# A change to a kernel

A Trainium2 kernel in raw Bass. Each change is traced through the code before it is run; then its result is given, and at the end why.

## The inputs

From the reference program:

~~~python
D_MODEL = 1024
BATCH = 1
SEQ = 1024
DEPTH = 1
HEAD_DIM = 64
ROPE_THETA = 10000.0
NORM_EPS = 1e-6
NEG_INF = -1e30
BIG = 1e4
NSA_HEADS = 8
NSA_KV_HEADS = 2
NSA_GROUP = NSA_HEADS // NSA_KV_HEADS
CMP_BLOCK = 32
CMP_STRIDE = 16
CMP_HIDDEN = 256
SLC_BLOCK = 64
SLC_TOPN = 8
SLC_LOCAL = 2
WINDOW = 512
NSA_QCHUNK = 64
DSA_HEADS = 8
IDX_HEADS = 4
IDX_DIM = 64
DSA_TOPK_MAX = 256
DSA_QCHUNK = 128
D_FF = -(-8 * D_MODEL // (3 * 256)) * 256
IN_SPLIT = (
    NSA_HEADS * HEAD_DIM,
    NSA_KV_HEADS * HEAD_DIM,
    NSA_KV_HEADS * HEAD_DIM,
    NSA_KV_HEADS * HEAD_DIM,
    NSA_KV_HEADS * HEAD_DIM,
    NSA_KV_HEADS * HEAD_DIM,
    NSA_KV_HEADS * HEAD_DIM,
    3 * NSA_HEADS,
    DSA_HEADS * HEAD_DIM,
    HEAD_DIM,
    HEAD_DIM,
    IDX_HEADS * IDX_DIM,
    IDX_DIM,
    IDX_HEADS,
    2 * D_MODEL,
)
D_IN = sum(IN_SPLIT)
kernel_name = 'hybrid_nsa_dsa_gated_block'
_drawn_inputs = setup_inputs
def setup_inputs(seed: int = 0) -> dict:
    key = jax.random.key(seed)
    ks = jax.random.split(key, 17)
    f32 = jnp.float32
    def w(k, shape, fan_in):
        return jax.random.normal(k, shape, f32) * fan_in ** -0.5
    def gain(k, shape):
        return 1.0 + 0.05 * jax.random.normal(k, shape, f32)
    return {
        'x': jax.random.normal(ks[0], (BATCH, SEQ, D_MODEL), f32),
        'norm_mix': gain(ks[1], (DEPTH, D_MODEL)),
        'w_in': w(ks[2], (DEPTH, D_MODEL, D_IN), D_MODEL),
        'cmp_pos_k': 0.1 * jax.random.normal(ks[3], (DEPTH, CMP_BLOCK, HEAD_DIM), f32),
        'cmp_w1_k': w(ks[4], (DEPTH, CMP_BLOCK * HEAD_DIM, CMP_HIDDEN), CMP_BLOCK * HEAD_DIM),
        'cmp_w2_k': w(ks[5], (DEPTH, CMP_HIDDEN, HEAD_DIM), CMP_HIDDEN),
        'cmp_pos_v': 0.1 * jax.random.normal(ks[6], (DEPTH, CMP_BLOCK, HEAD_DIM), f32),
        'cmp_w1_v': w(ks[7], (DEPTH, CMP_BLOCK * HEAD_DIM, CMP_HIDDEN), CMP_BLOCK * HEAD_DIM),
        'cmp_w2_v': w(ks[8], (DEPTH, CMP_HIDDEN, HEAD_DIM), CMP_HIDDEN),
        'w_branch_nsa': w(ks[9], (DEPTH, NSA_HEADS * HEAD_DIM, D_MODEL), NSA_HEADS * HEAD_DIM),
        'w_branch_dsa': w(ks[10], (DEPTH, DSA_HEADS * HEAD_DIM, D_MODEL), DSA_HEADS * HEAD_DIM),
        'w_out': w(ks[11], (DEPTH, D_MODEL, D_MODEL), D_MODEL),
        'norm_ffn': gain(ks[12], (DEPTH, D_MODEL)),
        'w_gate': w(ks[13], (DEPTH, D_MODEL, D_FF), D_MODEL),
        'w_up': w(ks[14], (DEPTH, D_MODEL, D_FF), D_MODEL),
        'w_down': w(ks[15], (DEPTH, D_FF, D_MODEL), D_FF),
        'norm_final': gain(ks[16], (D_MODEL,)),
    }
def setup_inputs(seed=0):
    import zlib
    import numpy as np
    out = dict(_drawn_inputs(seed))
    spreads = {}
    factors = {'norm_mix': 3.323, 'cmp_pos_k': 8.0, 'cmp_pos_v': 3.856, 'norm_ffn': 3.703}
    for name, (base, spread) in spreads.items():
        noise = np.random.default_rng([zlib.crc32(name.encode()), seed]).standard_normal(out[name].shape)
        drawn = base * np.exp(spread * noise) if base else spread * noise
        out[name] = __import__('jax').numpy.asarray(drawn.astype(out[name].dtype))
    for name, factor in factors.items():
        out[name] = (out[name] * factor).astype(out[name].dtype)
    return out
~~~

## The kernel

This version passes the check below. Parts that the changes do not touch are left out, as marked.

~~~python
from contextlib import ExitStack
import concourse.bass as bass
import numpy as np
from concourse import mybir
F32 = mybir.dt.float32
F32R = mybir.dt.float32r
BF16 = mybir.dt.bfloat16
I32 = mybir.dt.int32
ALU = mybir.AluOpType
ACT = mybir.ActivationFunctionType
X = mybir.AxisListType.X
P = 128
HD = 64
NEG = -1e30
BIG = 1e4
EPS = 1e-6
def nth(keys):
    return {k: n + 1 for n, k in enumerate(keys)}
def hybrid_block(nc, A, out, scratch):
    _, S, D = A["x"].shape
    FF = A["w_gate"].shape[2]
    NT, KT, FT = S // P, D // P, FF // P
    HALF, HT = S // 2, S // 2 // P
    H, KV, G = 8, 2, 4
# ... lines 25 to 31 left out
    HH = A["cmp_w1_k"].shape[2] // P
# ... lines 33 to 41 left out
    x_rows = A["x"][0].rearrange("(i p) d -> i p d", p=P)
    out_rows = out[0].rearrange("(i p) d -> i p d", p=P)
    w_in = A["w_in"][0].rearrange("(k p) c -> p k c", p=P)
    ctx = ExitStack()
    def sem(name):
        return ctx.enter_context(nc.semaphore(name))
    def sb(stack, name, shape, dt=F32):
        return stack.enter_context(nc.sbuf_tensor(name, shape, dt))
# ... lines 50 to 56 stand in the diff
    kbT = sb(mix, "kbT", [P, 2, S], F32R)
    v_b = sb(mix, "v_b", [P, NT, HD])
    v_slc = sb(mix, "v_slc", [P, NT, KV * HD])
    v_win = sb(mix, "v_win", [P, NT, KV * HD])
    nsa_gate = sb(mix, "nsa_gate", [P, NT, 3 * H])
# ... lines 62 to 74 left out
    one = ExitStack()
    xTh = sb(one, "xTh", [P, KT, S], F32R)
    xTl = sb(one, "xTl", [P, KT, S], F32R)
    RAW, RING = 2, 4
# ... lines 79 to 149 left out
    late = ExitStack()
    raw2, hi2, lo2 = ring_memory(late, "w2")
    hrow = sb(late, "h", [P, NT, D])
    with ExitStack() as s:
        sb(s, "skip_y", [P, 11008])
        mTh = sb(s, "mTh", [P, KT, S], F32R)
        mTl = sb(s, "mTl", [P, KT, S], F32R)
        gl = [sb(s, f"gates{n}", [P, 2, HALF]) for n in range(2)]
        ma = sb(s, "ma", [P, HALF])
        mb = sb(s, "mb", [P, HALF])
        mf = [sb(s, f"merged{n}", [P, HALF]) for n in range(2)]
# ... lines 161 to 166 stand in the diff
        sg = [sb(s, f"silu{n}", [P, HALF]) for n in range(2)]
        af = [sb(s, f"act{n}", [P, HALF]) for n in range(2)]
    hn = [sb(late, f"hn{n}", [P, D]) for n in range(2)]
    gain2 = sb(late, "gain2", [P, D])
    late.close()
# ... lines 172 to 178 stand in the diff
    NCH = len(items1)
    items1 += [[(w_in[:, :, o_gm + P * j:o_gm + P * (j + 1)], 0, KT, P)] for j in range(2 * KT)]
    wa = A["w_branch_nsa"][0].rearrange("(k p) c -> p k c", p=P)
    wb = A["w_branch_dsa"][0].rearrange("(k p) c -> p k c", p=P)
    wo = A["w_out"][0].rearrange("(k p) c -> p k c", p=P)
    wg = A["w_gate"][0].rearrange("(k p) c -> p k c", p=P)
    wu = A["w_up"][0].rearrange("(k p) c -> p k c", p=P)
    wd = A["w_down"][0].rearrange("(k p) c -> p k c", p=P)
# ... lines 187 to 189 left out
    for t in range(2):
        for f in range(FT):
            items2 += [[(w[:, :, P * f:P * (f + 1)], 0, KT, P)] for w in (wg, wu)]
        for n in range(2):
            items2 += [[(wd[:, 2 * a:2 * a + 2, 512 * n:512 * (n + 1)], 0, 2, 512)] for a in range(FT // 2)]
    Z_STEPS, G_STEPS = 8 * len(ORDER), 4 * KT
    free1 = [8 * (n // 4) + 7 if n < NCH else Z_STEPS + 2 * (n - NCH) + 1 for n in range(len(items1))]
    M_STEPS, O_STEPS, F_STEPS = 2 * KT, 2 * NT, FT
    free2 = [2 * j + 1 for j in range(KT)] + [M_STEPS + 8 * (n // 4) + 7 for n in range(8)]
    for t in range(2):
        at = M_STEPS + O_STEPS + 2 * F_STEPS * t
        free2 += [at + n // 2 for n in range(2 * FT)] + [at + FT + n for n in range(FT)]
    class Ring:
        def __init__(self, tag, items, free, raw, hi, lo):
# ... lines 204 to 206 left out
            self.hi_done, self.lo_done, self.freed = sem(f"{tag}_hi"), sem(f"{tag}_lo"), sem(f"{tag}_free")
# ... lines 208 to 211 left out
        def due(self, step, depth):
            return [n for n in range(depth, len(self.items)) if self.free[n - depth] == step]
        def used(self, n):
            parts = self.items[n]
            return parts[-1][1] + parts[-1][2] * parts[-1][3]
        def load(self, sp, n):
            if n >= RAW:
                sp.wait_ge(self.lo_done, n - RAW + 1)
# ... lines 220 to 222 left out
        def split_hi(self, act, n):
            act.wait_ge(self.raw_in[n % RAW], self.landed[n])
            if n >= RING:
                act.wait_ge(*self.gone[n - RING])
            u = self.used(n)
            nc.scalar.copy(self.hi[n % RING][:, 0:u], self.raw[n % RAW][:, 0:u]).then_inc(self.hi_done, 1)
        def split_lo(self, pool, n):
            pool.wait_ge(self.hi_done, n + 1)
            u = self.used(n)
            nc.gpsimd.tensor_tensor(self.lo[n % RING][:, 0:u], self.raw[n % RAW][:, 0:u],
                                    self.hi[n % RING][:, 0:u].bitcast(F32), ALU.subtract).then_inc(self.lo_done, 1)
        def parts(self, n, k):
            return tuple(x[n % RING][:, 0:self.used(n)].rearrange("p (k w) -> p k w", k=k)
                         for x in (self.hi, self.lo))
    w1 = Ring("w1", items1, free1, raw1, hi1, lo1)
    w2 = Ring("w2", items2, free2, raw2, hi2, lo2)
# ... lines 239 to 242 left out
    NA = 2 * NT
# ... lines 244 to 250 left out
    BR = {"slc": 0, "win": 1, "dsa": 2}
# ... lines 252 to 315 left out
    m_ps, m_done, mh_done, ml_done = sem("m_ps"), sem("m_done"), sem("mh"), sem("ml")
    xl_in = [sem(f"xl_in{n}") for n in range(2)]
    o_ps, h_done = sem("o_ps"), sem("h_done")
    gain_in = sem("gain_in")
    hq_done, hv_done, hd_done, hn_done = sem("hq"), sem("hv"), sem("hd"), sem("hn_done")
    ht_ps, hh_done, hl_done = sem("ht_ps"), sem("hh"), sem("hl")
    f_ps, sg_done, af_done, ah_done, al_done = sem("f_ps"), sem("sg"), sem("af"), sem("ah"), sem("al")
    d_ps, d_done, out_ready, stored = sem("d_ps"), sem("d_done"), sem("out_ready"), sem("stored")
# ... lines 324 to 332 left out
    w2.gone = [(m_ps, 2 * j + 2) for j in range(KT)]
# ... lines 334 to 344 left out
    def tok(i):
        return slice(P * i, P * (i + 1))
# ... lines 347 to 350 left out
    def windows(eng, n, done):
        for g in range(KV):
            src = kcvcT[HD * g:HD * (g + 1), n, :].rearrange("p (c s) -> p s c", s=CSTR)
            for u in range(2):
                for j in range(2):
                    last = eng.tensor_tensor(
# ... lines 357 to 372 left out
    def _(sp):
# ... lines 374 to 383 left out
        sp.dma_start(sinT[:], A["rope_sin"].rearrange("(i p) d -> p i d", p=P)).then_inc(table_in, 16)
# ... lines 385 to 413 left out
        sp.wait_ge(w1.lo_done, len(items1))
# ... lines 415 to 417 left out
        for n, kv in enumerate("kv"):
            sp.dma_start(w1c[n][:], A[f"cmp_w1_{kv}"][0].rearrange("(j p) c -> p j c", p=P)).then_inc(cw_in, 16)
            for r in range(2):
                sp.dma_start(w2c[n][:, :, r, :], A[f"cmp_w2_{kv}"][0].rearrange("(a p) d -> p a d", p=P))\
                    .then_inc(cw_in, 16)
                sp.dma_start(posc[n][HD * r:HD * (r + 1), :], A[f"cmp_pos_{kv}"][0].rearrange("j d -> d j"),
# ... lines 424 to 433 left out
            if k >= 2:
                sp.wait_ge(s_ps, 16 * (k - 1) if k <= NT + 1 else NU + 8 * (k - 1 - NT))
            sp.dma_start(qt[k % 2][:].rearrange("p h t -> p (h t)").bitcast(F32), qD[set_][i])\
                .then_inc(q_in[k % 2], 16)
        sp.wait_ge(pv_ps, len(units))
# ... lines 439 to 444 stand in the diff
            if m >= 2:
                sp.wait_ge(m_done, m - 1)
            j, half = m // 2, m % 2
            for b in range(2):
                sp.dma_start(gl[m % 2][:, b, :], gD[KT * b + j, :, HALF * half:HALF * (half + 1)])\
                    .then_inc(gl_in[m % 2], 16)
        sp.wait_ge(m_done, M_STEPS)
        for o in range(O_STEPS + 2):
            for n in w2.due(M_STEPS + o - 2, RAW + RING):
                w2.load(sp, n)
            if o >= O_STEPS:
                continue
            if o >= 2:
# ... lines 458 to 480 stand in the diff
        total = [0]
        def made(ins):
            ins.then_inc(consts, 1)
            total[0] += 1
            pool.wait_ge(consts, total[0])
        def select(ap, keep, fill, first, per_row, pattern):
            made(pool.affine_select(out=ap, in_=ap, compare_op=keep, fill=fill, base=first,
# ... lines 488 to 532 left out
        def block_bias(i):
# ... lines 534 to 540 left out
            for a in range(KV):
                last = nc.gpsimd.tensor_tensor(slcb[:, a, w - P:w], slcb[:, a, w - P:w], causal[:, S - P:S], ALU.add)
# ... lines 543 to 570 left out
    def _(act):
        a_ = nc.scalar
        for b in range(2):
            for i in range(HT * b, HT * (b + 1)):
# ... lines 575 to 577 left out
                a_.activation(blk[i % 2][:].rearrange("p b t -> p (b t)").bitcast(F32), xr[i % XR][:], ACT.Square,
                              accum_out=stat[:, 0, i:i + 1]).then_inc(sq_done, 1)
# ... lines 580 to 588 left out
        def z_evac(q):
            c, i = zsteps[q]
            ps = psA[:, q % 4, :]
# ... lines 592 to 625 left out
        def turned_out(q):
            c, i = zsteps[q]
            for g, n in enumerate(GROUPS[c]):
                k = turned[q, g]
                ps = psT[:, (NA + k - 1) % 4, :].rearrange("p (b t) -> p b t", b=4)
# ... lines 631 to 659 left out
        for v, (i, h) in enumerate(iunits):
            act.wait_ge(id_ps, v + 1)
            ps = psA2[:, v % 2, 0:P * (i + 1)]
# ... lines 663 to 665 left out
        for g in range(G_STEPS):
# ... lines 667 to 671 left out
            a_.activation(gst[g % 2][:], psA[:, g % 4, :], ACT.Sigmoid).then_inc(g_out, 1)
        act.wait_ge(g_ps, G_STEPS)
        for hh in range(HH):
            act.wait_ge(ch_ps, hh + 1)
            a_.activation(hid_k[:, hh, :], psA[:, hh, 0:P], ACT.Gelu_apprx_tanh).then_inc(ch_out, 1)
# ... lines 677 to 683 left out
        a_.copy(kcm[:, :, 0, :], psT[:, 0, 0:P].rearrange("p (g w) -> p g w", g=KV)).then_inc(ck_hi, 1)
        for u in range(STEPS6):
            i = cmp_tile(u - 1, C_TURN)
            if i is not None:
# ... lines 688 to 690 left out
                a_.copy(c_pT[:].rearrange("p a t -> p (a t)"), psT[:, g6["cp", i, 0] % 2, :]).then_inc(t_act, 1)
            if y_of(u - 1):
                key = ("y", *y_of(u - 1))
                act.wait_ge(t_ps, g6[key] + 1)
                a_.copy(yTh["dsa" if key[1] == "dsa" else "nsa"][:, :, tok(key[2])],
                        psT[:, g6[key] % 2, :].rearrange("p (k t) -> p k t", k=4)).then_inc(yh_done, 1)
            v = u - E_LAG
            a, i, h = at(v)
            if a:
# ... lines 700 to 704 left out
                a_.activation(p_sb[v % PR][:, 0:n], s_sb[v % 2][:, 0:n], ACT.Exp, scale=-1.0,
                              bias=nmax[:, BR[a], i, h:h + 1],
                              accum_out=psum_p[:, BR[a], i, h:h + 1]).then_inc(p_done, 1)
            v = u - T_LAG
            if at(v)[0]:
                evac_p(act, a_.copy, v, True)
            i = cmp_tile(u, C_EXP)
            if i is not None:
# ... lines 713 to 715 left out
                a_.activation(c_p[:], c_s[:], ACT.Exp, scale=HD ** -0.5).then_inc(ce_done, 1)
        for n in range(RING):
            w2.split_hi(act, n)
        for m in range(M_STEPS):
            for n in w2.due(m, RING):
                w2.split_hi(act, n)
# ... lines 722 to 743 stand in the diff
        def act_hi(fc):
            act.wait_ge(af_done, fc + 1)
# ... lines 746 to 754 stand in the diff
                fc = FT * t + f
                for n in w2.due(step + f, RING):
                    w2.split_hi(act, n)
                act.wait_ge(f_ps, fc + 1)
# ... lines 759 to 781 stand in the diff
            for n, ((ah, al), (bh, bl)) in enumerate(pairs):
                first, last = start and n == 0, stop and n == len(pairs) - 1
                pe.matmul(ps, ah, bh, start=first, stop=False)
                pe.matmul(ps, ah, bl, start=False, stop=False)
                mm = pe.matmul(ps, al, bh, start=False, stop=last)
            return mm
        def turn4(bank, blocks):
            for n, src in enumerate(blocks):
                mm = pe.transpose(bank[:, P * n:P * (n + 1)], src, ident[:])
            return mm
        pe.wait_ge(consts, 2)
        for n in range(NA):
# ... lines 794 to 797 left out
            turn4(psT[:, n % 4, :], [xs[i % 2][:, P * k:P * (k + 1)] for k in range(4 * g, 4 * g + 4)]).then_inc(xt_ps, 1)
        def z_step(q):
# ... lines 800 to 807 left out
            for a in range(KT // 2):
                n = 4 * (q // NT) + a
                if i == 0:
                    pe.wait_ge(w1.lo_done, n + 1)
                hi, lo = w1.parts(n, 2)
                mm = three(psA[:, q % 4, 0:width],
                           [((xTh[:, 2 * a + k, tok(i)], xTl[:, 2 * a + k, tok(i)]), (hi[:, k, :], lo[:, k, :]))
                            for k in range(2)], a == 0, a == KT // 2 - 1)
                if i == NT - 1 and a < KT // 2 - 1:
                    mm.then_inc(w1.freed, 1)
            mm.then_inc(z_ps, 1)
        def z_turn(q):
            c, i = zsteps[q]
            pe.wait_ge(bl_done, q + 1)
            for g, n in enumerate(GROUPS[c]):
# ... lines 823 to 828 left out
                turn4(psT[:, (NA + k - 1) % 4, :], src).then_inc(zt_ps, 1)
# ... lines 830 to 835 left out
        def scores(ps, q_, k_hi, k_lo, n):
            for c0, c1 in seg(n):
                pe.matmul(ps[:, c0:c1], q_, k_hi[:, c0:c1], start=True, stop=False)
                mm = pe.matmul(ps[:, c0:c1], q_, k_lo[:, c0:c1], start=False, stop=True)
# ... lines 840 to 848 left out
        for g in range(G_STEPS):
# ... lines 850 to 855 left out
            hi, lo = w1.parts(n, KT)
# ... lines 857 to 860 left out
        for n, done in ((0, cx_k), (1, cx_v)):
            pe.wait_ge(done, 8)
            for hh in range(HH):
                for j in range(JP):
                    mm = pe.matmul(psA[:, HH * n + hh, 0:P], w1c[n][:, j, P * hh:P * (hh + 1)],
# ... lines 866 to 869 left out
        for hh in range(HH):
            mm = pe.matmul(psT[:, 0, 0:P], w2c[0][:, hh, :, :].rearrange("p r d -> p (r d)"), hid_k[:, hh, :],
# ... lines 872 to 874 left out
        for g in range(KV):
            for hh in range(HH):
                mm = pe.matmul(psT[:, 1 + g, 0:HD], hid_v[:, hh, g, :, :].rearrange("p r w -> p (r w)"),
# ... lines 878 to 891 left out
        for u in range(STEPS6):
# ... lines 893 to 899 left out
            if a:
# ... lines 901 to 906 left out
                if a == "dsa":
                    k = NT + i
                    pe.wait_ge(q_in[k % 2], 16 * (k // 2 + 1))
                    mm = scores(psA2[:, u % 2, :], qt[k % 2][:, h, :], kbT[:, 0, cols], kbT[:, 1, cols], n)
                else:
# ... lines 912 to 914 left out
                    mm = scores(psA2[:, u % 2, :], qt[i % 2][:, h, :], kk[:, h // G, 0, cols], kk[:, h // G, 1, cols], n)
                mm.then_inc(s_ps, 1)
            v = u - V_LAG
            a, i, h = at(v)
            if a:
# ... lines 920 to 924 left out
                for k in range(n):
# ... lines 926 to 929 left out
                    mm = pe.matmul(bank[:, HD * h:HD * (h + 1)], pT[v % 2][:, k, :], val, start=(k == 0), stop=(k == n - 1))
                mm.then_inc(pv_ps, 1)
            i = cmp_tile(u, 0)
            if i is not None:
                pe.wait_ge(q_in[i % 2], 16 * (i // 2 + 1))
                bank = group(("cs", i, 0))
                for h in range(H):
                    ps, q_ = bank[:, HD * h:HD * (h + 1)], qt[i % 2][:, h, :]
                    pe.matmul(ps, q_, kcm[:, h // G, 0, :], start=True, stop=False)
                    mm = pe.matmul(ps, q_, kcm[:, h // G, 1, :], start=False, stop=True)
                mm.then_inc(t_ps, 1)
            i = cmp_tile(u, C_TURN)
            if i is not None:
                pe.wait_ge(cp_done, i + 1)
                turn4(group(("cp", i, 0)), [c_p[:, 2 * n:2 * n + 2, :].rearrange("p a w -> p (a w)") for n in range(4)])\
                    .then_inc(t_ps, 1)
            i = cmp_tile(u, C_OUT)
            if i is not None:
                pe.wait_ge(t_act, act_took["cp", i, 0])
                bank = group(("co", i, 0))
                for n in range(4):
                    mm = pe.matmul(bank[:, P * n:P * (n + 1)], c_pT[:, n, :], vbd[:, 2 * n // G, :], start=True, stop=True)
                mm.then_inc(t_ps, 1)
            if y_of(u):
# ... lines 954 to 956 left out
                turn4(group(("y", a, i)), [y[:, P * k:P * (k + 1)] for k in range(4)]).then_inc(t_ps, 1)
        pe.wait_ge(t_dve, len(dve_took))
        pe.wait_ge(s_done, len(units))
        for m in range(M_STEPS):
            j, half = m // 2, slice(HALF * (m % 2), HALF * (m % 2 + 1))
            pe.wait_ge(w2.lo_done, j + 1)
            if m >= 2:
                pe.wait_ge(m_done, m - 1)
            hi, lo = w2.parts(j, KT)
            for b, set_ in enumerate(("nsa", "dsa")):
                mm = three(psA[:, 2 * (m % 2) + b, :],
# ... lines 968 to 1006 stand in the diff
                    pe.wait_ge(w2.lo_done, item + 1)
                    hi, lo = w2.parts(item, KT)
                    mm = three(psA[:, 2 * (fc % 2) + b, :],
# ... lines 1010 to 1039 stand in the diff
        seq = [0]
        def signal(ins):
            ins.then_inc(dve_seq, 1)
            seq[0] += 1
            return seq[0]
# ... lines 1045 to 1048 left out
        def rstd(st, c):
            then(v_.reciprocal(st[:, 3, c], st[:, 2, c]))
            then(v_.tensor_tensor(st[:, 4, c], st[:, 3, c], st[:, 3, c], ALU.mult))
            then(v_.tensor_tensor(st[:, 4, c], st[:, 4, c], st[:, 1, c], ALU.mult))
            then(v_.tensor_scalar(st[:, 4, c], st[:, 4, c], -0.5, 1.5, ALU.mult, ALU.add))
            then(v_.tensor_tensor(st[:, 3, c], st[:, 3, c], st[:, 4, c], ALU.mult))
        def x_lo(i):
            for n in (2 * i, 2 * i + 1):
                g = n % 2
                dve.wait_ge(xh_done, n + 1)
                v_.tensor_tensor(xTl[:, 4 * g:4 * g + 4, tok(i)], psT[:, n % 4, :].rearrange("p (k t) -> p k t", k=4),
                                 xTh[:, 4 * g:4 * g + 4, tok(i)].bitcast(F32), ALU.subtract).then_inc(xl_done, 1)
        for b in range(2):
            c = slice(HT * b, HT * (b + 1))
            dve.wait_ge(sq_done, HT * (b + 1))
            v_.tensor_scalar(stat[:, 1, c], stat[:, 0, c], 1.0 / D, EPS, ALU.mult, ALU.add).then_inc(var_done, 1)
# ... lines 1065 to 1067 left out
            for i in range(HT * b, HT * (b + 1)):
                if i == 0:
                    dve.wait_ge(gain_in, 16)
                if i >= 2:
                    dve.wait_ge(xt_ps, 2 * (i - 1))
                v_.scalar_tensor_tensor(out=xs[i % 2][:], in0=xr[i % XR][:], scalar=stat[:, 3, i:i + 1], in1=gain1[:],
                                        op0=ALU.mult, op1=ALU.mult).then_inc(xs_done, 1)
# ... lines 1075 to 1077 left out
        def rope(q):
# ... lines 1079 to 1092 left out
            for col, n in ROPED[c]:
# ... lines 1094 to 1097 left out
                for lo_, hi_ in ((0, HD // 2), (HD // 2, 0)):
                    sin = sinT[:, i, lo_:lo_ + HD // 2].unsqueeze(1).to_broadcast([P, n, HD // 2])
                    last = v_.tensor_tensor(tmp[:, :, lo_:lo_ + HD // 2], src[:, :, hi_:hi_ + HD // 2], sin, ALU.mult)
            then(last)
            for col, n in ROPED[c]:
                w = n * HD
                last = v_.tensor_tensor(out_of(col, w), out_of(col, w), rot[:, col:col + w], ALU.add)
            last.then_inc(rope_done, 1)
        def block_lo(q):
# ... lines 1107 to 1110 left out
            for col, n, b in QBLK[c]:
                last = v_.tensor_tensor(t[:, b:b + n, HD:P], heads(r[:, col:col + n * HD], n),
                                        t[:, b:b + n, 0:HD].bitcast(F32), ALU.subtract)
            for col, b in KBLK[c]:
                last = v_.tensor_tensor(t[:, b + 1, :].rearrange("p (r d) -> p r d", r=2),
# ... lines 1116 to 1215 left out
        def block_ranks(i):
            dve.wait_ge(bs_done, i - TOPN // 2 + 1)
            for a in range(KV):
# ... lines 1219 to 1221 left out
                last = v_.tensor_tensor(cmp_b[:, a], other, own, ALU.is_equal)
            then(last)
            for a in range(KV):
                last = v_.tensor_tensor(cmp_b[:, a], cmp_b[:, a], lower[:], ALU.mult)
# ... lines 1226 to 1231 left out
        def unit_scores(u):
# ... lines 1233 to 1246 left out
            v_.tensor_tensor_reduce(out=s_sb[u % 2][:, 0:w], in0=psA2[:, u % 2, 0:w], in1=bias, scale=-(HD ** -0.5),
                                    scalar=3e38, op0=ALU.add, op1=ALU.min,
                                    accum_out=nmax[:, BR[a], i, h:h + 1]).then_inc(s_done, 1)
# ... lines 1250 to 1256 left out
        def scaled(a, i):
            ps = heads(psT[:, 2 + o6[a, i] % 2, :], H)
# ... lines 1259 to 1270 left out
        def cmp_out(i):
# ... lines 1272 to 1275 left out
            v_.tensor_tensor(heads(ya[(n - 1) % 2][:], H), heads(psT[:, g6["co", i, 0] % 2, :], H),
                             nsa_gate[:, i, 0:H].unsqueeze(2).to_broadcast([P, H, HD]), ALU.mult).then_inc(t_dve, 1)
        rowed, c_summed = {}, {}
        for u in range(STEPS6):
# ... lines 1280 to 1283 left out
            if y_of(u - 1):
# ... lines 1285 to 1287 left out
                v_.tensor_tensor(yTl[set_][:, :, tok(i)], psT[:, g6[key] % 2, :].rearrange("p (k t) -> p k t", k=4),
                                 yTh[set_][:, :, tok(i)].bitcast(F32), ALU.subtract).then_inc(t_dve, 1)
# ... lines 1290 to 1311 left out
        def merged_lo(m):
            j, half = m // 2, slice(HALF * (m % 2), HALF * (m % 2 + 1))
            dve.wait_ge(mh_done, m + 1)
            v_.tensor_tensor(mTl[:, j, half], mf[m % 2][:], mTh[:, j, half].bitcast(F32), ALU.subtract).then_inc(ml_done, 1)
        for m in range(M_STEPS):
            dve.wait_ge(m_ps, m + 1)
            dve.wait_ge(gl_in[m % 2], 32 * (m // 2 + 1))
            if m >= 1:
                dve.wait_ge(m_done, m)
            v_.tensor_tensor(ma[:], psA[:, 2 * (m % 2), :], gl[m % 2][:, 0, :], ALU.mult)
            then(v_.tensor_tensor(mb[:], psA[:, 2 * (m % 2) + 1, :], gl[m % 2][:, 1, :], ALU.mult))
            if m >= 2:
                dve.wait_ge(mh_done, m - 1)
                dve.wait_ge(ml_done, m - 1)
            v_.tensor_tensor(mf[m % 2][:], ma[:], mb[:], ALU.add).then_inc(m_done, 1)
# ... lines 1327 to 1389 stand in the diff
def rope_tables(seq):
    half = HD // 2
    freq = (10000.0 ** (-np.arange(half, dtype=np.float64) / half)).astype(np.float32)
    angle = np.arange(seq, dtype=np.float32)[:, None] * freq[None, :]
    cos, sin = np.cos(angle), np.sin(angle)
    return np.concatenate([cos, cos], 1), np.concatenate([-sin, sin], 1)
def kernel(**inputs):
# ... lines 1397 to 1403 left out
    A = {name: nc.dram_tensor(f"in_{name}_dram", a.shape, F32, kind="ExternalInput").ap() for name, a in arrays.items()}
    out = nc.dram_tensor("out_dram", (1, seq, d), F32, kind="ExternalOutput").ap()
    nt = seq // P
    scratch = {name: nc.dram_tensor(f"scratch_{name}", shape, F32, kind="Internal").ap() for name, shape in {
        "q_nsa": (nt, P, 8 * P), "q_dsa": (nt, P, 8 * P), "k_slc": (P, 4, seq), "k_win": (P, 4, seq),
        "gates": (2 * d // P, P, seq)}.items()}
    hybrid_block(nc, A, out, scratch)
    r = run_bass_kernel_spmd(nc, [feeds], core_ids=[0])
    return np.asarray(r.results[0]["out_dram"])
~~~

## The check

Each version is built for the chip and then run in the instruction-level simulator with its race detector on. The run must end, and the outputs must be finite and agree with the reference within bounds. A version can fail by a data race, a semaphore race, a deadlock, NaN or inf, wrong values, a read of memory that it has not written, or a refusal by the build. The simulator fills memory that was never written with NaN and refuses most reads of bytes that still belong to an earlier tile. The race detector takes semaphore waits and drains, with what follows from them, as order. Queue order serves between TensorE's matmuls and transposes, except in the row-tile case below; on another engine it does not order a compute instruction's write after an earlier compute instruction's read, whatever the distance. It also counts as data races, when nothing orders them, two engines on one PSUM bank and 32-partition quadrant, reads included; two matmuls from different row tiles of one tiling mode into one bank and quadrant; and two Pool instructions in which different Q7 cores both read or both write the same 16 partitions, the cores being counted from each operand's start partition. A wait on an engine's compute instruction covers its earlier compute instructions. Most reads of SBUF or PSUM bytes last written under another tensor's name are refused, padding included.

## Change 1, to the kernel above

~~~diff
--- before.py
+++ after.py
@@ -50,7 +50,7 @@
     base, mix = ExitStack(), ExitStack()
     ident = sb(base, "ident", [P, P])
     stat = sb(base, "stat", [P, 5, 8])
-    hstat = sb(base, "h_stat", [P, 4, 5, 4])
+    hstat = sb(base, "h_stat", [P, 2, 5, NT])
     causal = sb(mix, "causal_bias", [P, S], BF16)
     winb = sb(mix, "window_bias", [P, WIN + P], BF16)
     cmpb = sb(mix, "cmp_bias", [P, NT, 64])
@@ -161,6 +161,8 @@
         xl = [gl[n][:, 0, :] for n in range(2)]
     hTh = sb(late, "hTh", [P, KT, HALF], F32R)
     hTl = sb(late, "hTl", [P, KT, HALF], F32R)
+    with ExitStack() as s:
+        squares = sb(s, "squares", [P, D])
     aTh = sb(late, "aTh", [P, FT, HALF], F32R)
     aTl = sb(late, "aTl", [P, FT, HALF], F32R)
     with ExitStack() as s:
@@ -172,7 +174,9 @@
     base.close()
     psA = ctx.enter_context(nc.psum_tensor("psA", [P, 4, 512], F32))
     psT = ctx.enter_context(nc.psum_tensor("psT", [P, 4, 512], F32))
-    psA2 = psA[:].rearrange("p (a b) c -> p a (b c)", a=2)
+    psA2, psT2 = (ps[:].rearrange("p (a b) c -> p a (b c)", a=2) for ps in (psA, psT))
+    TURN_AT = [12, 13, 14, 14]
+    OUT_AT = 6
     def chunk_items(src, first, width):
         return [[(src[:, 2 * n:2 * n + 2, first:first + width], 0, 2, width)] for n in range(KT // 2)]
     items1 = sum((chunk_items(w_in, *COLS[c]) for c in ORDER), [])
@@ -439,6 +443,7 @@
         sp.wait_ge(t_dve, len(dve_took))
         for n in range(RAW + RING):
             w2.load(sp, n)
+        sp.dma_start(gain2[:], A["norm_ffn"][0:1, :].to_broadcast([P, D])).then_inc(gain_in, 16)
         for m in range(M_STEPS):
             for n in w2.due(m - 2, RAW + RING):
                 w2.load(sp, n)
@@ -458,23 +463,25 @@
                 sp.wait_ge(h_done, o - 1)
             n, i = o // NT, o % NT
             sp.dma_start(xl[o % 2], x_rows[i][:, 512 * n:512 * (n + 1)]).then_inc(xl_in[o % 2], 16)
-        sp.wait_ge(h_done, O_STEPS)
-        sp.dma_start(gain2[:], A["norm_ffn"][0:1, :].to_broadcast([P, D])).then_inc(gain_in, 16)
+        def store(i):
+            sp.wait_ge(out_ready, i + 1)
+            sp.dma_start(out_rows[i], hrow[:, i, :]).then_inc(stored, 16)
         for t in range(2):
             at_ = M_STEPS + O_STEPS + 2 * FT * t
             for f in range(FT):
                 for n in w2.due(at_ + f, RAW + RING):
                     w2.load(sp, n)
-            if t == 0:
-                sp.wait_ge(hn_done, 2 * HT)
-                sp.dma_start(gain2[:], A["norm_final"].rearrange("(a d) -> a d", a=1).to_broadcast([P, D]))\
-                    .then_inc(gain_in, 16)
+                if t == 1 and OUT_AT <= f - 1 < OUT_AT + HT:
+                    store(f - 1 - OUT_AT)
             for a in range(FT):
                 for n in w2.due(at_ + FT + a, RAW + RING):
                     w2.load(sp, n)
-            for b in range(HT):
-                sp.wait_ge(out_ready, HT * t + b + 1)
-                sp.dma_start(out_rows[HT * t + b], hrow[:, HT * t + b, :]).then_inc(stored, 16)
+                if t == 0 and a == FT // 2 - 1:
+                    sp.wait_ge(hn_done, NT)
+                    sp.dma_start(gain2[:], A["norm_final"].rearrange("(a d) -> a d", a=1).to_broadcast([P, D]))\
+                        .then_inc(gain_in, 16)
+        for i in range(HT, NT):
+            store(i)
         sp.wait_ge(stored, 16 * NT)
     @block.gpsimd
     def _(pool):
@@ -722,22 +729,19 @@
             act.wait_ge(m_done, m + 1)
             j, half = m // 2, m % 2
             a_.copy(mTh[:, j, HALF * half:HALF * (half + 1)], mf[m % 2][:]).then_inc(mh_done, 1)
-        for o in range(O_STEPS):
-            for n in w2.due(M_STEPS + o, RING):
-                w2.split_hi(act, n)
-        def norm_squares(r, t):
-            for b in range(HT):
-                if b >= 2:
-                    act.wait_ge(hq_done, HT * r + b - 1)
-                a_.activation(hn[b % 2][:], hrow[:, HT * t + b, :], ACT.Square, accum_out=hstat[:, r, 0, b:b + 1])\
-                    .then_inc(hq_done, 1)
-            act.wait_ge(hv_done, r + 1)
-            a_.activation(hstat[:, r, 2, :], hstat[:, r, 1, :], ACT.Sqrt).then_inc(hd_done, 1)
-        def turn_h(t):
-            for n in range(8 * t, 8 * t + 8):
-                b, g = n // 2 % HT, n % 2
+        def squared(r, i, scratch):
+            if r == 0 and i >= 1:
+                act.wait_ge(hq_done, i)
+            a_.activation(scratch, hrow[:, i, :], ACT.Square, accum_out=hstat[:, r, 0, i:i + 1]).then_inc(hq_done, 1)
+        def root(r, c, n):
+            act.wait_ge(hv_done, n)
+            a_.activation(hstat[:, r, 2, c], hstat[:, r, 1, c], ACT.Sqrt).then_inc(hd_done, 1)
+        def turned_h(i):
+            b = i % HT
+            for g in range(2):
+                n = 2 * i + g
                 act.wait_ge(ht_ps, n + 1)
-                if t and n == 8:
+                if n == 8:
                     act.wait_ge(f_ps, FT)
                 a_.copy(hTh[:, 4 * g:4 * g + 4, tok(b)], psT[:, n % 4, :].rearrange("p (k t) -> p k t", k=4))\
                     .then_inc(hh_done, 1)
@@ -746,9 +750,20 @@
             if fc >= FT:
                 act.wait_ge(d_ps, 8)
             a_.copy(aTh[:, fc % FT, :], af[fc % 2][:]).then_inc(ah_done, 1)
-        act.wait_ge(h_done, O_STEPS)
-        norm_squares(0, 0)
-        turn_h(0)
+        for o in range(O_STEPS):
+            for n in w2.due(M_STEPS + o - 1, RING):
+                w2.split_hi(act, n)
+            if o >= NT:
+                act.wait_ge(h_done, o + 1)
+                squared(0, o - NT, squares[:])
+            if o == O_STEPS - HT - 1:
+                root(0, slice(0, HT), 1)
+            for b in range(HT):
+                if o == TURN_AT[b] + 1:
+                    turned_h(b)
+        for n in w2.due(M_STEPS + O_STEPS - 1, RING):
+            w2.split_hi(act, n)
+        root(0, slice(HT, NT), 2)
         for t in range(2):
             step = M_STEPS + O_STEPS + 2 * FT * t
             for f in range(FT):
@@ -759,23 +774,28 @@
                 if fc >= 2:
                     act.wait_ge(af_done, fc - 1)
                 if f < 2:
-                    act.wait_ge(ht_ps, 16 if t else 8)
-                    act.wait_ge(hq_done, HT * (3 if t else 1))
+                    act.wait_ge(ht_ps, 2 * HT * (t + 1))
                 a_.activation(sg[fc % 2][:], psA[:, 2 * (fc % 2), :], ACT.Silu).then_inc(sg_done, 1)
                 if f >= 1:
                     act_hi(fc - 1)
+                if t == 1 and f < HT:
+                    if f == 0:
+                        act.wait_ge(d_done, 8)
+                    squared(1, f, psT2[:, f % 2, :])
+                if t == 1 and f == HT:
+                    root(1, slice(0, HT), 3)
             act_hi(FT * t + FT - 1)
-            if t == 0:
-                act.wait_ge(al_done, FT)
-                norm_squares(1, 1)
-                turn_h(1)
             for a in range(FT):
                 for n in w2.due(step + FT + a, RING):
                     w2.split_hi(act, n)
-            act.wait_ge(d_done, 8 * (t + 1))
-            if t == 1:
-                act.wait_ge(al_done, 2 * FT)
-            norm_squares(2 + t, t)
+                if t == 0 and a % 2 and a // 2 < HT:
+                    turned_h(HT + a // 2)
+        for b in range(HT):
+            act.wait_ge(d_done, 12 + b + 1)
+            if b >= 2:
+                act.wait_ge(hq_done, NT + HT + b - 1)
+            squared(1, HT + b, psA2[:, b % 2, :])
+            root(1, slice(HT + b, HT + b + 1), 4 + b)
     @block.tensor
     def _(pe):
         def three(ps, pairs, start=True, stop=True):
@@ -968,39 +988,47 @@
                            [((hi[:, 4 * b + k, :], lo[:, 4 * b + k, :]), (yTh[set_][:, k, half], yTl[set_][:, k, half]))
                             for k in range(4)])
             mm.then_inc(m_ps, 1)
-        pe.wait_ge(ml_done, M_STEPS)
-        pe.wait_ge(m_done, M_STEPS)
+        def turn_h(i):
+            pe.wait_ge(hn_done, i + 1)
+            for g in range(2):
+                n = 2 * i + g
+                if n >= 4:
+                    pe.wait_ge(hl_done, n - 3)
+                turn4(psT[:, n % 4, :], [hn[i % 2][:, P * k:P * (k + 1)] for k in range(4 * g, 4 * g + 4)])\
+                    .then_inc(ht_ps, 1)
         for o in range(O_STEPS):
             n, i = o // NT, o % NT
             if o >= 4:
                 pe.wait_ge(h_done, o - 3)
+            else:
+                pe.wait_ge(m_done, M_STEPS - 1 + o // 2)
             for a in range(KT // 2):
                 item = KT + 4 * n + a
                 if i == 0:
                     pe.wait_ge(w2.lo_done, item + 1)
+                if o == 0:
+                    pe.wait_ge(ml_done, 4 * a + 3)
+                elif o == HT:
+                    pe.wait_ge(ml_done, M_STEPS)
                 hi, lo = w2.parts(item, 2)
                 mm = three(psA[:, o % 4, :], [((mTh[:, 2 * a + k, tok(i)], mTl[:, 2 * a + k, tok(i)]), (hi[:, k, :], lo[:, k, :]))
                                               for k in range(2)], a == 0, a == KT // 2 - 1)
                 if i == NT - 1 and a < KT // 2 - 1:
                     mm.then_inc(w2.freed, 1)
             mm.then_inc(o_ps, 1)
-        def turn_h(t):
-            for n in range(8 * t, 8 * t + 8):
-                b, g = n // 2, n % 2
-                pe.wait_ge(hn_done, b + 1)
-                if n >= 4:
-                    pe.wait_ge(hl_done, n - 3)
-                turn4(psT[:, n % 4, :], [hn[b % 2][:, P * k:P * (k + 1)] for k in range(4 * g, 4 * g + 4)])\
-                    .then_inc(ht_ps, 1)
-        turn_h(0)
-        pe.wait_ge(h_done, O_STEPS)
+            for b in range(HT):
+                if TURN_AT[b] == o:
+                    turn_h(b)
+        pe.wait_ge(h_done, O_STEPS - 2)
         item = KT + 8
         for t in range(2):
             pe.wait_ge(hl_done, 8 * (t + 1))
-            if t:
-                pe.wait_ge(d_done, 4)
             for f in range(FT):
                 fc = FT * t + f
+                if fc == 1:
+                    pe.wait_ge(h_done, O_STEPS)
+                if t == 1 and f < 2:
+                    pe.wait_ge(d_done, 4)
                 if fc >= 2:
                     pe.wait_ge(af_done, fc - 1)
                 for b in range(2):
@@ -1010,30 +1038,39 @@
                                [((hi[:, k, :], lo[:, k, :]), (hTh[:, k, :], hTl[:, k, :])) for k in range(KT)])
                     item += 1
                 mm.then_inc(f_ps, 1)
-            if t == 0:
-                turn_h(1)
-            pe.wait_ge(al_done, FT * (t + 1))
+            def down(n, a, b, item):
+                banks, end = psA if n == 0 else psT, a == FT // 2 - 1
+                if a == 0:
+                    if n == 0:
+                        pe.wait_ge(af_done, FT * (t + 1) - 1 + b // 2)
+                    elif t == 1:
+                        pe.wait_ge(d_done, 8)
+                        pe.wait_ge(hd_done, 3)
+                    else:
+                        pe.wait_ge(hl_done, 2 * NT)
+                hi, lo = w2.parts(item, 2)
+                mm = three(banks[:, b, :],
+                           [((aTh[:, 2 * a + k, tok(b)], aTl[:, 2 * a + k, tok(b)]), (hi[:, k, :], lo[:, k, :]))
+                            for k in range(2)], a == 0, end)
+                if end:
+                    mm.then_inc(d_ps, 1)
+                return mm
             for n in range(2):
-                if n == 0:
-                    pe.wait_ge(af_done, FT * (t + 1))
-                else:
-                    pe.wait_ge(hl_done, 16)
-                    if t:
-                        pe.wait_ge(d_done, 8)
-                banks = psA if n == 0 else psT
-                for a in range(FT // 2):
-                    pe.wait_ge(w2.lo_done, item + 1)
-                    hi, lo = w2.parts(item, 2)
-                    end = a == FT // 2 - 1
+                together = RING if (t, n) == (1, 1) else 1
+                for a in range(FT // 2 - together + 1):
+                    for k in range(together if a == FT // 2 - together else 1):
+                        pe.wait_ge(w2.lo_done, item + k + 1)
+                    pe.wait_ge(al_done, FT * t + 2 * a + 2)
+                    if a == FT // 2 - together:
+                        pe.wait_ge(al_done, FT * (t + 1))
                     for b in range(HT):
-                        mm = three(banks[:, b, :],
-                                   [((aTh[:, 2 * a + k, tok(b)], aTl[:, 2 * a + k, tok(b)]), (hi[:, k, :], lo[:, k, :]))
-                                    for k in range(2)], a == 0, end)
-                        if end:
-                            mm.then_inc(d_ps, 1)
-                    if not end:
+                        for k in range(together if a == FT // 2 - together else 1):
+                            mm = down(n, a + k, b, item + k)
+                    if a < FT // 2 - 1 and together == 1 or a < FT // 2 - together:
                         mm.then_inc(w2.freed, 1)
                     item += 1
+                    if (t, n) == (0, 0) and a % 2 and a // 2 < HT:
+                        turn_h(HT + a // 2)
     @block.vector
     def _(dve):
         v_ = nc.vector
@@ -1327,63 +1364,82 @@
             if m >= 1:
                 merged_lo(m - 1)
         merged_lo(M_STEPS - 1)
+        def rooted(r, c, n, squares_done):
+            dve.wait_ge(hq_done, squares_done)
+            v_.tensor_scalar(hstat[:, r, 1, c], hstat[:, r, 0, c], 1.0 / D, EPS, ALU.mult, ALU.add).then_inc(hv_done, 1)
+            dve.wait_ge(hv_done, n)
+            dve.wait_ge(hd_done, n)
+            rstd(hstat[:, r], c)
+        def normed(i):
+            if i >= 2:
+                dve.wait_ge(ht_ps, 2 * (i - 1))
+            v_.scalar_tensor_tensor(out=hn[i % 2][:], in0=hrow[:, i, :], scalar=hstat[:, 0, 3, i:i + 1], in1=gain2[:],
+                                    op0=ALU.mult, op1=ALU.mult).then_inc(hn_done, 1)
+        def h_lo(i):
+            for g in range(2):
+                n = 2 * i + g
+                dve.wait_ge(hh_done, n + 1)
+                v_.tensor_tensor(hTl[:, 4 * g:4 * g + 4, tok(i % HT)], psT[:, n % 4, :].rearrange("p (k t) -> p k t", k=4),
+                                 hTh[:, 4 * g:4 * g + 4, tok(i % HT)].bitcast(F32), ALU.subtract).then_inc(hl_done, 1)
+        def act_lo(fc):
+            dve.wait_ge(ah_done, fc + 1)
+            v_.tensor_tensor(aTl[:, fc % FT, :], af[fc % 2][:], aTh[:, fc % FT, :].bitcast(F32), ALU.subtract)\
+                .then_inc(al_done, 1)
+        def scaled_out(i):
+            v_.scalar_tensor_tensor(out=hrow[:, i, :], in0=hrow[:, i, :], scalar=hstat[:, 1, 3, i:i + 1],
+                                    in1=gain2[:], op0=ALU.mult, op1=ALU.mult).then_inc(out_ready, 1)
+        def down_sum(t, n, b):
+            dve.wait_ge(d_ps, 8 * t + 4 * n + b + 1)
+            piece = hrow[:, HT * t + b, 512 * n:512 * (n + 1)]
+            v_.tensor_tensor(piece, piece, (psA if n == 0 else psT)[:, b, :], ALU.add).then_inc(d_done, 1)
         for o in range(O_STEPS):
             n, i = o // NT, o % NT
             dve.wait_ge(o_ps, o + 1)
             dve.wait_ge(xl_in[o % 2], 16 * (o // 2 + 1))
             v_.tensor_tensor(hrow[:, i, 512 * n:512 * (n + 1)], psA[:, o % 4, :], xl[o % 2], ALU.add).then_inc(h_done, 1)
-        def norm(r, t):
-            dve.wait_ge(hq_done, HT * (r + 1))
-            v_.tensor_scalar(hstat[:, r, 1, :], hstat[:, r, 0, :], 1.0 / D, EPS, ALU.mult, ALU.add).then_inc(hv_done, 1)
-            dve.wait_ge(hv_done, r + 1)
-            dve.wait_ge(hd_done, r + 1)
-            rstd(hstat[:, r], slice(0, HT))
-            dve.wait_ge(gain_in, 16 * min(r + 2, 3) if r != 1 else 32)
+            if o == O_STEPS - HT - 1:
+                rooted(0, slice(0, HT), 1, HT)
+                dve.wait_ge(gain_in, 32)
+                normed(0)
+                normed(1)
             for b in range(HT):
-                i = HT * t + b
-                if r < 2:
-                    if b >= 2:
-                        dve.wait_ge(ht_ps, 8 * t + 2 * (b - 1))
-                    v_.scalar_tensor_tensor(out=hn[b % 2][:], in0=hrow[:, i, :], scalar=hstat[:, r, 3, b:b + 1], in1=gain2[:],
-                                            op0=ALU.mult, op1=ALU.mult).then_inc(hn_done, 1)
-                    if b >= 1:
-                        h_lo(t, b - 1)
-                else:
-                    v_.scalar_tensor_tensor(out=hrow[:, i, :], in0=hrow[:, i, :], scalar=hstat[:, r, 3, b:b + 1],
-                                            in1=gain2[:], op0=ALU.mult, op1=ALU.mult).then_inc(out_ready, 1)
-            if r < 2:
-                h_lo(t, HT - 1)
-        def h_lo(t, b):
-            for g in range(2):
-                n = 8 * t + 2 * b + g
-                dve.wait_ge(hh_done, n + 1)
-                v_.tensor_tensor(hTl[:, 4 * g:4 * g + 4, tok(b)], psT[:, n % 4, :].rearrange("p (k t) -> p k t", k=4),
-                                 hTh[:, 4 * g:4 * g + 4, tok(b)].bitcast(F32), ALU.subtract).then_inc(hl_done, 1)
-        def act_lo(fc):
-            dve.wait_ge(ah_done, fc + 1)
-            v_.tensor_tensor(aTl[:, fc % FT, :], af[fc % 2][:], aTh[:, fc % FT, :].bitcast(F32), ALU.subtract)\
-                .then_inc(al_done, 1)
-        norm(0, 0)
+                if o == TURN_AT[b] + 1:
+                    h_lo(b)
+                    if b + 2 < HT:
+                        normed(b + 2)
+        rooted(0, slice(HT, NT), 2, NT)
         for t in range(2):
             for f in range(FT):
                 fc = FT * t + f
                 dve.wait_ge(sg_done, fc + 1)
+                if f < 2:
+                    dve.wait_ge(ht_ps, 2 * HT * (t + 1))
                 if fc >= 2:
                     dve.wait_ge(ah_done, fc - 1)
                     dve.wait_ge(al_done, fc - 1)
                 v_.tensor_tensor(af[fc % 2][:], sg[fc % 2][:], psA[:, 2 * (fc % 2) + 1, :], ALU.mult).then_inc(af_done, 1)
                 if f >= 1:
                     act_lo(fc - 1)
+                if t == 1 and f == OUT_AT - 1:
+                    rooted(1, slice(0, HT), 3, NT + HT)
+                    dve.wait_ge(gain_in, 48)
+                if t == 1 and OUT_AT <= f < OUT_AT + HT:
+                    scaled_out(f - OUT_AT)
             act_lo(FT * t + FT - 1)
             if t == 0:
-                norm(1, 1)
+                dve.wait_ge(al_done, FT)
+                normed(HT)
+                normed(HT + 1)
+                for b in range(HT):
+                    h_lo(HT + b)
+                    if b + 2 < HT:
+                        normed(HT + b + 2)
             for n in range(2):
                 for b in range(HT):
-                    dve.wait_ge(d_ps, 8 * t + 4 * n + b + 1)
-                    piece = hrow[:, HT * t + b, 512 * n:512 * (n + 1)]
-                    v_.tensor_tensor(piece, piece, (psA if n == 0 else psT)[:, b, :], ALU.add).then_inc(d_done, 1)
-            dve.wait_ge(d_done, 8 * (t + 1))
-            norm(2 + t, t)
+                    down_sum(t, n, b)
+                    if (t, n) == (1, 1):
+                        rooted(1, slice(HT + b, HT + b + 1), 4 + b, NT + HT + b + 1)
+                        scaled_out(HT + b)
     ctx.close()
 INS = ["x", "norm_mix", "w_in", "cmp_pos_k", "cmp_w1_k", "cmp_w2_k", "cmp_pos_v", "cmp_w1_v", "cmp_w2_v",
        "w_branch_nsa", "w_branch_dsa", "w_out", "norm_ffn", "w_gate", "w_up", "w_down", "norm_final"]
~~~

### Trace

1. Hunks in order.
   - `hstat` goes from [P,4,5,4] to [P,2,5,NT], 80 floats either way.
   - `squares` [P,D] is allocated and freed under `aTh`.
   - `psT2`, `TURN_AT = [12, 13, 14, 14]` and `OUT_AT = 6` are new.
   - SP: the first `gain2` load moves before the M loop; stores of rows 0-3 move into the second F loop; the `norm_final` load moves to t=0, a=10.
   - ACT: `squared`, `root` and `turned_h` are spread through the O, F and down loops, using `hq_done`, `hv_done`, `hd_done`, `hh_done`.
   - PE: `turn_h` moves into the O and down loops, and waits on `ml_done`, `m_done`, `h_done` and `al_done` become finer; `down` groups the last four items for (1,1).
   - DVE: `rooted`, `normed`, `h_lo`, `scaled_out` and `down_sum` are interleaved likewise.

2. Constants. S=1024, so NT=8, KT=8, HALF=512, HT=4. D_FF=2816, so FT=22. M_STEPS=O_STEPS=16. Second-half indices are fc=22+f.

3. Space. Is `squares` safe? It takes 4096 bytes where `aTh` (45056 bytes) follows, so the top does not move. It starts 32768 bytes past `hrow`, inside `skip_y` (44032 bytes), clear of `mTh`. The first `aTh` copy waits `af_done` 1, and DVE reaches that only after `rooted(0, slice(HT, NT), 2, NT)` has waited `hq_done` 8. All the squares are finished by then.

4. O loop, PE banks. For o=0,1 `pe.wait_ge(m_done, M_STEPS - 1 + o // 2)` is 15, covering m=14 on banks 0,1; for o=2,3 it is 16, covering banks 2,3. At o=0, `ml_done` 4a+3 covers columns 2a and 2a+1 of half 0 (m=4a and 4a+2). At o=4 it is 16. Each operand is covered.

5. O loop, norm handshake. ACT at o=8..11 waits `h_done` 9..12 and issues four squares, then `root(0, slice(0, HT), 1)` at o=11. DVE at o=11 first increments `h_done` to 12, then waits `hq_done` 4 and increments `hv_done` to 1. ACT proceeds, `hd_done` becomes 1, and DVE goes on to `normed(0)`, `normed(1)`. Both sides sit at the same o, with DVE's prior dependency on ACT already met.

6. Turns. PE turns row 0 after o=12, row 1 after 13, rows 2 and 3 after 14. DVE at o=13 runs `h_lo(0)`, `normed(2)`; at 14 `h_lo(1)`, `normed(3)`. Row 3 (n=6,7) needs `hl_done` 3 and 4 plus `hn_done` 4, all from DVE's o=14, which needs `o_ps` 15, already issued. ACT's `turned_h(1)` at o=14 follows `h_done` 15. No cycle appears here.

7. Shared bytes. `hn0` and `hn1` overlay the silu and act tiles. At t=1, ACT and DVE both wait `ht_ps` 16 for f<2; DVE's `normed(4)` follows `al_done` 22. `hn0` also meets `merged`, but by o=11 DVE has `o_ps` 12, after PE's `ml_done` 16. These overlays are ordered.

8. Down loop, t=0. PE turns rows 4..7 after a=1,3,5,7; ACT's `turned_h` sits at the same a after its split. `normed(7)` needs `ht_ps` 12, from a=3. SP's wait `hn_done` 8 at a=10 can thus be met with the ring loaded ahead. The `down` banks 0,1 wait `af_done` 21 (fc=20) and banks 2,3 wait 22. This half drains.

9. Second F loop, squares in PSUM. ACT at f=0 waits `d_done` 8, then writes `psT2` slot 0; f=2 rewrites it. Is that ordered? At f=2 `act_hi(23)` waits `af_done` 24, which DVE posts after `sg_done` 24, an ACT instruction issued after the f=0 square. The rewrite is ordered.

10. Does the second-half root meet its partner? ACT has `if t == 1 and f == HT: root(1, slice(0, HT), 3)`, so at f=4, and `root` begins with `act.wait_ge(hv_done, n)`, here 3. The only increments of `hv_done` are in `rooted`: the first at o=11, the second after the O loop, the third under `if t == 1 and f == OUT_AT - 1`, which is f=5, and the rest later. Before the third, the value is 2.

11. What does DVE need to reach that line? Each trip begins `dve.wait_ge(sg_done, fc + 1)`; at f=5, fc=27, so 28. ACT's silus through f=4 are fc=0..26, giving `sg_done` 27. The 28th is ACT's activation at f=5, behind the `hv_done` 3 wait in ACT's in-order queue. DVE therefore stays at `sg_done` 28 and ACT at `hv_done` 3.

12. Can another path break it? DVE's f=4 trip runs `af` for fc=26 and `act_lo(25)`, whose `ah_done` 26 came from `act_hi(25)` ahead of the root, and there is no `rooted`. No other engine increments `hv_done` or `sg_done` in the printed lines, and the semaphore names are local to this part. The cycle stands on every schedule: PE then halts at `af_done`, SP at `out_ready`.

13. Remaining places. The (1,1) grouping waits four `lo_done` values, and RING is 4, so it fits. `rooted(1, ..., 4 + b, ...)` pairs with ACT's per-row `root(..., 4 + b)` after its loops, and `d_done` 13+b matches `down_sum`. The early `gain2` load writes bytes whose previous owners are in left-out lines; SP has waited `pv_ps` and `t_dve` in full, but the owners cannot be checked.

14. Weighing. The early `gain2` load is only a possible race on unseen lines. The f=4 against f=5 mismatch is certain: ACT waits for a third `hv_done` that DVE can post only after a silu queued behind that wait. The forecast is a deadlock in the second half of the feed-forward loop.

Verdict before the run: it deadlocks (chance of passing: 4 in 100).

### Result

The version failed with a data race.

~~~text
RaceCondition: Single-core race (core 0)
WRITE(w2_hi3) without proper synchronization with prior op READ(w2_hi3) which is Pool instruction #166, but this WRITE is only synchronized with Pool instructions through #165.
Prior Instruction I-1078 :  PL TensorTensor wait:S[w2_hi]>=12 out=[dt.float32r@w2_lo3_set:[[1024, 128], [1, 1024]]] in=[dt.float32@w2_raw1_set:[[1024, 128], [1, 1024]], dt.float32@w2_hi3_set:[[1024, 128], [1, 1024]]] op=AluOpType.subtract  update:S[w2_lo]++1
Current Instruction I-3331 : ACT TensorCopy wait:S[m_ps]>=16 out=[dt.float32r@w2_hi3_set:[[1024, 128], [1, 1024]]] in=[dt.float32@w2_raw1_set:[[1024, 128], [1, 1024]]]  update:S[w2_hi]++1
~~~

## Trying a fix

The prior Pool instruction waits `w2_hi` 12, so it is `split_lo(11)`. The current ACT copy waits `m_ps` 16, which is `w2.gone[7]`, so it is `split_hi(11)`, run a second time. Item 11 falls due when `free2[7]`, 2*7+1 = 15, is reached. The M loop calls `w2.due(m, RING)` through m=15; the changed O loop asks `M_STEPS + o - 1`, again 15 at o=0. The duplicate overwrites `w2_hi3` without awaiting Pool's read, and shifts `hi_done` by one.
Step 15 must be served once. Skipping it at o=0 keeps the lag and the closing request for step 31; SP's requests already join at 13 and 14.
A separate fault is mended too: steps 10 and 11 show ACT's root at f=4 against DVE's f=5; ACT's moves to `OUT_AT - 1`.

~~~diff
--- before.py
+++ after.py
@@ -752,5 +752,5 @@
             a_.copy(aTh[:, fc % FT, :], af[fc % 2][:]).then_inc(ah_done, 1)
         for o in range(O_STEPS):
-            for n in w2.due(M_STEPS + o - 1, RING):
+            for n in w2.due(M_STEPS + o - 1, RING) if o else []:
                 w2.split_hi(act, n)
             if o >= NT:
@@ -783,5 +783,5 @@
                         act.wait_ge(d_done, 8)
                     squared(1, f, psT2[:, f % 2, :])
-                if t == 1 and f == HT:
+                if t == 1 and f == OUT_AT - 1:
                     root(1, slice(0, HT), 3)
             act_hi(FT * t + FT - 1)
~~~

ACT then splits steps 0 to 15 in the M loop, 16 to 30 in the O loop and 31 after it, so each item raises `hi_done` once. At f=5 ACT posts `sg_done` 28 and `act_hi(26)` before waiting `hv_done` 3; DVE can reach `rooted` and then take `hd_done` 3. Neither edit changes space. The main remaining risk is the early `gain2` load, or a handshake against left-out lines; the printed counts otherwise agree, so a pass is likely. Chance of passing: 85 in 100.

The patched version passed the check.

The run confirms that the two edits together pass; the patched version was not run on a chip. Skipping o=0 cures the race: item 11 is split once, and the one-step lag and the closing call stay. No run tested either edit alone, so neither the deadlock nor its mend is proven by itself, and the early `gain2` load is cleared only by the check.

## Why change 1 failed

The deciding rule is in the message: a write by one engine after another engine's read needs a wait that covers that read. `split_hi` waits on `raw_in` and `gone`, never on `lo_done`. For a first split `gone` suffices, because the slot's earlier item has been used; a repeat finds the same `gone` already met. The kernel before the change used `M_STEPS + o`, so its calls did not overlap.

The second fault rests on queue order: a wait in ACT's queue holds back every later silu, so it cannot depend on one of them.

A chip could be harmed too, by the code's own counts (not run): the spare `hi_done` increment makes 13, so Pool's `split_lo(12)`, whose only printed wait is `hi_done` 13, can run before item 12 is split, overwriting lo slot 0 that item 8 still needs.

The trace in hindsight. No step visited `for n in w2.due(M_STEPS + o - 1, RING):` in ACT's O loop. Step 1 lists ACT's norm functions and omits the shift from `M_STEPS + o`. Step 4 looks at PE's O loop, and steps 5 and 6 walk ACT's without its first statement, so the set of steps passed to `due` was assumed still to be covered once.

The cycle in steps 10 and 11 is sound. Step 12 misplaces SP, though: with ACT stopped at f=4, SP's loads at f=5 wait for a `lo_done` that never comes, before the first `store` at f=7 could wait on `out_ready`. That deadlock comes later than the race, and no run shows it. Step 14 is wrong to leave only a possible race on unseen lines and to rank the deadlock first.

To carry over. When the step offset of a ring's refill call is changed in one of several consecutive loops, list every step value passed across all the loops and check that each value at which an item falls due occurs exactly once, since a repeated one re-runs a split and adds a spare semaphore increment, and a missing one leaves its item unsplit.
